# A change to a kernel

A Trainium2 kernel in raw Bass. Each change is traced through the code before it is run; then its result is given, and at the end why.

## The inputs

From the reference program:

~~~python
D_MODEL = 1024
BATCH = 1
SEQ = 256
DEPTH = 2
DEC_BATCH = 8
DEC_SEQ = 8
PAST_LEN = 2048
PAGE_SIZE = 128
HEAD_DIM = 64
N_HEADS = 8
N_KV_HEADS = 2
GROUP = N_HEADS // N_KV_HEADS
ATTN_DIM = N_HEADS * HEAD_DIM
KV_DIM = N_KV_HEADS * HEAD_DIM
WINDOW = 128
ATTN_SCALE = HEAD_DIM ** -0.5
CONV_DIM = 256
CONV_WIDTH = 3
N_MEM = 256
MEM_HEADS = 4
MEM_DIM = MEM_HEADS * HEAD_DIM
N_BRANCH = 3
IN_DIM = ATTN_DIM + 2 * KV_DIM + 3 * CONV_DIM + MEM_DIM + N_BRANCH * D_MODEL
D_FF = 2816
N_EXPERTS = 8
TOP_K = 2
N_DENSE = (DEPTH + 1) // 2
N_MOE = DEPTH // 2
ALPHA = (2 * DEPTH) ** 0.25
BETA = (8 * DEPTH) ** -0.25
LN_EPS = 1e-5
kernel_name = "hybrid_swa_sink_shortconv_memxattn_moe_deepnorm_step"
~~~

The reference program's inputs, by name, type and shape:

~~~text
x_prompt: float32 [1, 256, 1024]
x_sample: float32 [8, 8, 1024]
mem_prompt: float32 [1, 256, 1024]
cache_win_k: float32 [2, 8, 128, 2, 64]
cache_win_v: float32 [2, 8, 128, 2, 64]
cache_conv: float32 [2, 8, 2, 256]
cache_mem_k: float32 [2, 8, 256, 4, 64]
cache_mem_v: float32 [2, 8, 256, 4, 64]
w_in: float32 [2, 1024, 4864]
conv_w: float32 [2, 3, 256]
sink: float32 [2, 8]
p_attn: float32 [2, 512, 1024]
p_conv: float32 [2, 256, 1024]
p_mem: float32 [2, 256, 1024]
w_o: float32 [2, 1024, 1024]
w_mem_k: float32 [2, 1024, 256]
w_mem_v: float32 [2, 1024, 256]
ln1_g: float32 [2, 1024]
ln1_b: float32 [2, 1024]
ln2_g: float32 [2, 1024]
ln2_b: float32 [2, 1024]
ffn_w_gate: float32 [1, 1024, 2816]
ffn_w_up: float32 [1, 1024, 2816]
ffn_w_down: float32 [1, 2816, 1024]
router_w: float32 [1, 1024, 8]
router_b: float32 [1, 8]
exp_w_gate: float32 [1, 8, 1024, 2816]
exp_w_up: float32 [1, 8, 1024, 2816]
exp_w_down: float32 [1, 8, 2816, 1024]
~~~

## The kernel

This version passes the check below. Parts that the changes do not touch are left out, as marked.

~~~python
from contextlib import ExitStack
import concourse.bass as bass
from concourse import mybir
F32 = mybir.dt.float32
F32R = mybir.dt.float32r
BF16 = mybir.dt.bfloat16
I32 = mybir.dt.int32
U32 = mybir.dt.uint32
ALU = mybir.AluOpType
ACT = mybir.ActivationFunctionType
AX = mybir.AxisListType.X
P = 128
D = 1024
KD = D // P
# ... lines 15 to 18 left out
T = NP + NS
HD = 64
NEG = -1.0e30
SCALE = HD ** -0.5
# ... lines 23 to 29 left out
NE = 8
# ... lines 31 to 59 left out
        at, width = HIDDEN[h]
# ... lines 61 to 114 left out
    after = {0: [], 1: [("event", "memk", 0, 0)], 3: []}
# ... lines 116 to 128 left out
        after[w].sort(key=lambda x: 3 if x[0] == "event" and x[1] != "probs" else order[x[0]])
# ... lines 130 to 136 left out
EVENT_NO = {e: n for n, e in enumerate(EVENTS)}
# ... lines 138 to 147 left out
OUT_NO = {o: n for n, o in enumerate(OUTS)}
MEM_BORROWS = {OUT_NO["pmem", 3]: 6, OUT_NO["pmem", 4]: 7}
MEM_LAST = range(OUT_NO["pmem", 5], OUT_NO["pmem", KD - 1] + 1)
BEFORE_MEM = [e[1:] for w in sorted(SLOTS) if w < layer_units(0).index(("pmem", 0, 0)) for e in SLOTS[w] if e[0] == "event"][-1]
AFTER_MEM = EVENTS[EVENTS.index(BEFORE_MEM) + 1]
OUT_SIGNAL, _mid = {}, 0
for _k, _u in enumerate(layer_units(0)):
# ... lines 155 to 160 left out
MERGE_NO = {o: n for n, o in enumerate(MERGES)}
# ... lines 162 to 164 left out
def build_trunk(nc, A, O):
    with ExitStack() as ctx:
        base = (nc.sbuf_base + 63) // 64 * 64
        end = nc.sbuf_usable_end
        place = {"at": base}
        def at(name, shape, dt, offset):
            words = 1
            for s in shape[1:]:
                words *= s
            assert offset + 4 * words <= end, (name, offset + 4 * words - end)
            return nc.alloc_sbuf_tensor_at(name, shape, dt, offset=offset)
        def take(name, shape, dt=F32):
# ... lines 177 to 179 left out
            t = at(name, shape, dt, place["at"])
            place["at"] += (4 * words + 31) // 32 * 32
            return t
        def sem(name):
            return ctx.enter_context(nc.semaphore(name))
        ring_at = place["at"]
        raw = [at(f"raw{s}", [P, UNIT], F32, ring_at + 4 * UNIT * s) for s in range(RING)]
        low = [at(f"low{s}", [P, UNIT], F32R, ring_at + 4 * UNIT * s) for s in range(RING)]
        place["at"] = ring_at + 4 * UNIT * RING
        high = [take(f"high{s}", [P, UNIT], F32R) for s in range(HI_RING)]
        x_at = place["at"]
        x = take("x", [P, KD, T])
        ident = take("ident", [P, P])
        mean_of_at = place["at"]
# ... lines 194 to 196 left out
        vecs = take("vecs", [P, 76])
        sink_p = take("sink_p", [P, 2, 8])
        sink_s = take("sink_s", [P, 2, 2])
        small_at = place["at"]
        small = take("small", [P, 64])
        eps = take("eps", [P, 1])
        rb = take("rb", [NE, 1])
        std_at = place["at"]
        std = take("std", [P, T])
        iota_i = at("iota_i", [P, P], I32, place["at"] - 4 * T)
        ulast = take("ulast", [P, 2, 18])
        uout_at = place["at"]
        uout = take("uout", [18, 256])
        iota_f = take("iota_f", [P, P])
        row_i = take("row_i", [P, 4], I32)
        row_f = take("row_f", [P, 4])
# ... lines 213 to 218 stand in the diff
        gate = take("gate", [P, KD, T])
        sq_dense = at("sq_dense", [P, KD, T], F32, mix_at)
        merged = take("merged", [P, KD, T])
        hbc = at("hbc", [P, 6, T], F32, place["at"] - 4 * KD * T)
# ... lines 223 to 230 left out
        oah_at = place["at"]
# ... lines 232 to 240 left out
        mem_kT_at = place["at"]
# ... lines 242 to 246 left out
        wstage = at("wstage", [P, NB, P], F32, place["at"] - 4 * 3 * 2048)
        xstage = at("xstage", [P, 3, D], F32, mix_at)
        mstage = at("mstage", [P, 2, D], F32, mix_at + 12288)
# ... lines 250 to 258 left out
        stats = [at(f"stats{i}", [P, 6, T], F32, stats_at[i]) for i in range(2)]
        S1, S2, SQ, SHIFT, MU = 0, 1, 2, 4, 5
        POOL_TILES = (1, 2, 3, 4)
# ... lines 262 to 267 stand in the diff
        xtokh = take("xtokh", [P, 2, D], F32R)
        xtokl = take("xtokl", [P, 2, D], F32R)
        xsam = take("xsam", [P, D], F32R)
        xel = take("xel", [P, KD, 2 * P], F32R)
        acc = take("acc", [P, 3, D])
# ... lines 273 to 275 left out
        ygh_at = place["at"]
        ygh = take("ygh", [P, 2, D], F32R)
        ygl = take("ygl", [P, 2, D], F32R)
        slot = take("slot", [P, 2, 3 * P], F32R)
        logit = take("logit", [P, 3, NE])
# ... lines 281 to 284 left out
        oh1 = take("oh1", [P, 3, NE])
        oh2 = take("oh2", [P, 3, NE])
        chosen = take("chosen", [P, 3, NE])
        posm = take("posm", [P, 3, NE])
        gates = take("gates", [P, 3, ROUNDS * NE + 2])
        pos = take("pos", [P, 3, ROUNDS * NE + 2])
# ... lines 291 to 293 left out
        moe_end = place["at"]
        place["at"] = small_at
        chosenb = take("chosenb", [P, 3, NE], BF16)
# ... lines 297 to 300 left out
        assert place["at"] <= small_at + 256
# ... lines 302 to 304 left out
        rw = at("rw", [P, KD, NE], F32, uout_at + 768)
        place["at"] = moe_end
        yraw = [nc.alloc_sbuf_tensor_at(f"yraw{j}", [P, D], F32, offset=ygh_at + 4 * D * j) for j in range(2)]
        place_tmp, place_row, share = top[:, :, 0:2], top[:, :, 2:4], top[:, :, 4:6]
        place_idx, token_idx, rank_e, limit = topi[:, :, 0:2], topi[:, :, 2:4], chosen, cnt[:, 0:1]
        row_at = [rows_at + 4 * D * i for i in range(5)] + [rows_at]
        rows = [nc.alloc_sbuf_tensor_at(f"rows{i}", [P, D], F32, offset=o) for i, o in enumerate(row_at)]
        slots_in = [nc.alloc_sbuf_tensor_at(f"slots_in{j}", [P, D], F32, offset=rows_at + 4 * D * j) for j in range(2)]
        ybuf = nc.dram_tensor("ybuf", (ROUNDS * NE * P, D), F32).ap()
        xeh = at("xeh", [P, KD, 2 * P], F32R, x_at)
        onehot = at("onehot", [P, 3, 2, P], F32R, mean_of_at)
        logitT = at("logitT", [NE, T], F32, std_at)
        yout = at("yout", [P, 3, D], F32, scratch_at)
        junk = at("junk", [P, 3, D], F32, scratch_at + 4 * 3 * D)
        ext_at = end - 4 * UNIT * (RING_MOE - RING)
        ext_at -= ext_at % 64
        assert place["at"] <= ext_at, place["at"] - ext_at
# ... lines 322 to 324 left out
        gain = at("gain", [P, D], F32, ring_at + 4 * UNIT)
        shift = at("shift", [P, D], F32, ring_at + 4 * UNIT + 4 * D)
        low_moe = low + [at(f"low{s}", [P, UNIT], F32R, ext_at + 4 * UNIT * (s - RING))
                         for s in range(RING, RING_MOE)]
        ps = ctx.enter_context(nc.psum_tensor("ps", [P, 8, 512], F32))
        ps_sc = ps[:, 4:6, :].rearrange("p b (s w) -> p (b s) w", w=256)
        ps_tr = ps[:, 6:8, :]
        FIRST, BUSY, FOLD_SQ, FOLD_MEAN = 4, 5, 6, 7
        MEAN = (3, 0, 3)
# ... lines 334 to 339 stand in the diff
        lo_done = sem("lo_done")
        unit_done = sem("unit_done")
        zeroed = sem("zeroed")
# ... lines 343 to 348 left out
        ld_const = sem("ld_const")
# ... lines 350 to 386 left out
        centered_late = sem("centered_late")
# ... lines 388 to 394 left out
        centered = sem("centered")
# ... lines 396 to 398 left out
        rstd_mm = sem("rstd_mm")
        std_done = sem("std_done")
        rstd_done = sem("rstd_done")
        normed = sem("normed")
        xh_done = sem("xh_done")
        x_new = sem("x_new")
        x_done = sem("x_done")
        xl_done = sem("xl_done")
        ff_silu = sem("ff_silu")
        ff_h = sem("ff_h")
# ... lines 409 to 415 stand in the diff
        rt_exp = sem("rt_exp")
        rt_sel = sem("rt_sel")
# ... lines 418 to 464 left out
        START = [(bank, k % 3, 4 * (k // 3)) for k, bank in enumerate((2, 3, 4, 5, 6, 7))]
        START += [(bank, k // 2, 4 * (k % 2)) for k, bank in enumerate((4, 5, 6, 7))]
# ... lines 467 to 528 left out
        def _(sp):
# ... lines 530 to 554 left out
            def expert_unit(e, m):
                unit = EXPERT[m % NX]
                s = (m + MOE_FIRST) % RING_MOE
                if unit[0] == "d":
                    i = unit[1]
                    src = A["exp_w_down"][0][expert(e), 256 * i:256 * i + 256, :]
                    sp.dma_start(tiled(raw_moe[s], D), src.rearrange("o (k p) n -> p (o k) n", p=P)).then_inc(ld[s], 16)
# ... lines 562 to 595 left out
            sp.wait_ge(y_blank, 16 * ROUNDS * NE // 2)
# ... lines 597 to 604 left out
            for buf, name in ((gain, "ln2_g"), (shift, "ln2_b")):
                sp.dma_start(buf[:, :], A[name][1:2, :].to_broadcast([P, D])).then_inc(ld_gb, 16)
# ... lines 607 to 613 left out
        def _(pool):
# ... lines 615 to 622 left out
            pool.memset(mean_of[:, :], 1.0 / D).then_inc(const, 1)
# ... lines 624 to 648 left out
            for l in range(2):
                pool.dma_start(sink_p[:, l, :], A["sink"][l:l + 1, :].to_broadcast([P, 8])).then_inc(ld_const, 16)
                for kv in range(2):
                    for b in range(4):
# ... lines 653 to 655 left out
                        ).then_inc(ld_const, 16)
# ... lines 657 to 676 left out
            def centre(L):
                pool.wait_ge(mean_cp, L + 1)
                for f in POOL_TILES:
                    pool.tensor_tensor(x[:, f, :], x[:, f, :], stats[L % 2][:, MU, :], ALU.subtract).then_inc(centered, 1)
            for l in range(2):
# ... lines 682 to 718 left out
                if l == 1:
                    pool.dma_start(rw[:, :, :], A["router_w"][0].rearrange("(k p) e -> p k e", p=P)).then_inc(ld_const, 16)
                    pool.dma_start(rb[:, :], A["router_b"][0:1, :].rearrange("o e -> e o")).then_inc(ld_const, 16)
# ... lines 722 to 763 left out
        CONST_LOADS = 18 * 16
        @block.scalar
        def _(act):
            def hi(n):
# ... lines 768 to 773 left out
                act.activation(high[n % HI_RING][:, columns(n)], raw[n % RING][:, columns(n)], ACT.Copy).then_inc(hi_done, 1)
            def hi_moe(step, m):
# ... lines 776 to 778 left out
                act.activation(high[(N_DENSE + m) % HI_RING][:, :], raw_moe[s][:, :], ACT.Copy).then_inc(hi_done, 1)
            def start_part(k):
# ... lines 781 to 784 left out
                act.activation((xh if k < X_STARTS else mTh)[:, f:f + 4, t0:t0 + tn], src, ACT.Copy).then_inc(start_hi, 1)
            for h, done in ((0, first_hi), (1, hi_done)):
# ... lines 787 to 789 left out
                act.activation(high[0][:, HALVES[h]], raw[0][:, HALVES[h]], ACT.Copy).then_inc(done, 1)
            hi(1)
            act.wait_ge(const, CONSTS)
            def memory():
                for n, u in enumerate(MEM_UNITS):
                    hi(UNIT_OF[u] + AHEAD)
                    if n in (1, 2):
                        l = n - 1
                        act.wait_ge(mkT_tr, l + 1)
                        act.activation(mkT[:, l, :, :], ps[:, 4 + l, :].rearrange("p (a m) -> p a m", m=256),
                                       ACT.Copy).then_inc(mkT_cp, 1)
            def event_copy(l, e):
                kind, g, r = e
                act.wait_ge(tr_mm, l * N_EVENTS + EVENT_NO[e] + 1)
                if kind == "memk":
                    act.activation(mem_kT[:, 2 * r:2 * r + 2, :, :],
                                   ps_tr[:, :, :].rearrange("p b (a m) -> p b a m", m=256), ACT.Copy).then_inc(tr_cp, 1)
                elif kind == "kvtok":
# ... lines 808 to 811 left out
                    act.activation(uext[:, :, NP + 2:].rearrange("p f (b t) -> p f b t", t=TS + 2)[:, :, :, 0:2],
                                   ps_tr[:, 0, 384:416].rearrange("p (f b r) -> p f b r", f=2, r=2),
                                   ACT.Copy).then_inc(tr_cp, 1)
                elif kind == "conv":
                    act.activation(uout[:, :], ps_tr[0:18, 0, 0:256], ACT.Copy).then_inc(tr_cp, 1)
                elif kind == "wink":
                    act.activation(win_kT[:, :, :], ps_tr[:, :, :].rearrange("p b (s m) -> p (b s) m", m=P),
                                   ACT.Copy).then_inc(tr_cp, 1)
                else:
# ... lines 821 to 823 left out
                    if jk == "smem":
                        act.activation(pT[:, :, 0:128], ps_tr[:, :, 0:128], ACT.Copy).then_inc(tr_cp, 1)
                    elif jk == "pmem" or (jk == "pwin" and ji[0] == 1):
                        act.activation(pT[:, :, :], ps_tr[:, :, :], ACT.Copy).then_inc(tr_cp, 1)
                    elif jk == "pwin":
                        act.activation(pT[:, 0, :], ps_tr[:, 0, :], ACT.Copy).then_inc(tr_cp, 1)
                    else:
                        act.activation(pT[:, 0, :], ps_tr[:, 0, :], ACT.Copy)
                        act.activation(pT[0:64, 1, :], ps_tr[0:64, 1, :], ACT.Copy).then_inc(tr_cp, 1)
            def exps(l, j):
# ... lines 834 to 842 left out
                for g in range(n):
                    src, scale = (sc, 1.0) if win else (ps_sc, SCALE)
                    last = act.activation(sc[:, g, 0:w], src[:, g, 0:w], ACT.Exp, bias=small[:, 8 + g:9 + g],
                                          scale=scale, accum_out=small[:, 16 + g:17 + g])
# ... lines 847 to 849 left out
            def by_token(l, j):
                act.wait_ge(pvt_mm, 2 * l + JOBS[j][1] + 1)
                act.activation(otok[:, :], ps[:, 3, 0:256], ACT.Copy).then_inc(pvt_cp, 1)
            def o_copy(l, j):
                act.wait_ge(pv_mm, l * NJ + j + 1)
                for high_part, _, view, src in attention_out(j):
                    last = act.activation(view(high_part), src, ACT.Copy)
                last.then_inc(o_hi, 1)
            def z_copy(l, f):
                wait_out(act, l, ("z", f))
                src = ps[:, out_bank(l, OUT_NO[("z", f)]), 0:T]
                if 2 <= f < 6:
                    for a in range(2):
# ... lines 863 to 865 left out
                        act.activation(qT[to, g, :], src[of, 0:NP], ACT.Copy)
                        last = act.activation(qS[to, :, g, :], src[of, NP:T].rearrange("p (b t) -> p b t", t=TS), ACT.Copy)
                elif 6 <= f < 8:
                    last = act.activation(kvT[:, f - 6, :], src, ACT.Copy)
                elif 8 <= f < 14:
                    last = act.activation(hbc[:, f - 8, :], src, ACT.Copy)
                elif f < 2:
                    p = f
                    act.wait_ge(zeroed, 2 * l + 2)
                    act.activation(qmT[:, p, :], src[:, 0:NP], ACT.Copy)
                    for a in range(2):
                        h = slice(64 * a, 64 * a + 64)
                        last = act.activation(qm_diag[h, p, :, (2 * p + a) * 8:(2 * p + a) * 8 + 8],
                                              src[h, NP:T].rearrange("p (b t) -> p b t", t=8), ACT.Copy)
                else:
# ... lines 881 to 884 left out
                    last = act.activation(gate[:, g, :], src, ACT.Tanh, scale=0.5)
                last.then_inc(z_cp, 1)
            def first_mean(L):
                act.wait_ge(first_mm, L + 1)
                act.activation(stats[L % 2][:, SHIFT, :], ps[:, FIRST, 0:T], ACT.Copy, scale=4.0).then_inc(first_cp, 1)
            def square(L, f):
# ... lines 891 to 895 left out
                act.activation(stats[L % 2][:, SQ + f % 2, :], x[:, f, :], ACT.Square).then_inc(squared, 1)
            def layer_norm(L, split, vec):
                sq = sq_dense
# ... lines 899 to 902 left out
                square(L, KD - 1)
                act.wait_ge(var_done, L + 1)
# ... lines 905 to 915 stand in the diff
                    if split and f >= 3:
                        rounded(f - 1)
                if split:
                    rounded(KD - 1)
            def mixer(l):
                units = layer_units(l)
                for i, u in enumerate(units):
                    n = UNIT_OF[u]
                    hi(n + AHEAD)
                    if u[0] == "z":
# ... lines 926 to 929 left out
                        if i == BETWEEN_TILES:
                            continue
                        if u[2] == 9:
                            act.wait_ge(conv_done, l + 1)
                            act.activation(och[:, :, :], hbc[:, 4:6, :], ACT.Copy).then_inc(och_done, 1)
                    if l == 0 and i == 0:
                        for k in range(X_STARTS, len(START)):
                            start_part(k)
                        continue
# ... lines 939 to 949 left out
                    if u[0] == "pattn":
                        for f in range(4 * u[2], 4 * u[2] + 4):
                            act.wait_ge(merge_done, l * len(MERGES) + MERGE_NO[("pattn", f)] + 1)
                            act.activation(xh[:, f, :], merged[:, f, :], ACT.Copy, scale=0.5).then_inc(mh_done, 1)
# ... lines 954 to 960 left out
            for i in range(NBLK):
                for half in range(2):
                    hi(UNIT_OF[("fg" if half == 0 else "fu", 0, i)] + AHEAD)
                    if half == 0 and i >= 1:
                        act.wait_ge(ff_h, i)
                        act.activation(hTh[:, 2 * i - 2:2 * i, :], hfull[:, (i - 1) % 2, :, :], ACT.Copy).then_inc(ff_hi, 1)
# ... lines 967 to 972 left out
            act.activation(hTh[:, 2 * NBLK - 2:2 * NBLK, :], hfull[:, (NBLK - 1) % 2, :, :], ACT.Copy).then_inc(ff_hi, 1)
# ... lines 974 to 980 left out
            act.wait_ge(y_blank, 16 * ROUNDS * NE // 2)
# ... lines 982 to 984 left out
            def xtok_hi(k):
                t, half = k % 3, slice(512 * (k // 3), 512 * (k // 3) + 512)
                act.wait_ge(xt_mm, k + 1)
                if t < 2:
                    act.activation(xtokh[:, t, half], ps[:, XT_BANK[k], :], ACT.Copy).then_inc(xt_hi, 1)
                else:
                    act.activation(xsam[:, half], ps[:, XT_BANK[k], :], ACT.Copy).then_inc(xt_hi, 1)
            def gathered(first, c, bank=7, scale=1.0 / ALPHA):
                act.wait_ge(gath_mm, first + (c + 1))
                act.activation(xeh[:, 2 * c:2 * c + 2, :], ps[:, bank, :].rearrange("p (f s) -> p f s", s=2 * P),
                               ACT.Copy, scale=scale).then_inc(xe_hi, 1)
            def hidden_hi(at, h):
                tiles = HIDDEN[h][1] // P
# ... lines 998 to 1006 stand in the diff
            xtok_hi(5)
            def residual(k):
                half = slice(512 * (k // 3), 512 * (k // 3) + 512)
                act.wait_ge(xt_lo, k + 1)
                act.activation(acc[:, k % 3, half], ps[:, XT_BANK[k], :], ACT.Copy, scale=ALPHA).then_inc(acc_cp, 1)
# ... lines 1012 to 1020 left out
            act.activation(row_f[:, 2:3], eps[:, 0:1], ACT.Copy).then_inc(e_silu, 1)
            def pair_of_experts(step, before=0, first=False, final=False):
                act.activation(row_f[:, 3:4], eps[:, 0:1], ACT.Silu)
                for m in range(NPAIR):
# ... lines 1025 to 1035 left out
                    if n == NX - 1 and not final:
# ... lines 1037 to 1039 left out
                        act.activation(yraw[j][:, :], ps[:, 0:2, :].rearrange("p b n -> p (b n)"), ACT.Copy).then_inc(y_out, 1)
                    if n == NX - 1 and final:
# ... lines 1042 to 1044 left out
                        for h in LAST_PARTS[j]:
                            act.activation(ygh[:, j, h], ps[:, 0:2, :].rearrange("p b n -> p (b n)")[:, h], ACT.Copy,
                                           scale=gs[:, j:j + 1]).then_inc(y_hi, 1)
# ... lines 1048 to 1055 left out
            def total_of(t):
                act.wait_ge(acc_done, t + 4)
                act.activation(yout[:, t, :], acc[:, t, :], ACT.Copy, accum_out=stat[:, t, 0:1]).then_inc(sum_done, 1)
            def deviation(t):
                act.wait_ge(mean_done, t + 1)
                act.activation(junk[:, t, :], acc[:, t, :], ACT.Square, bias=stat[:, t, 1:2],
                               accum_out=stat[:, t, 2:3]).then_inc(sq_sum, 1)
                act.wait_ge(sq_sum, t + 1)
                act.activation(stat[:, t, 3:4], stat[:, t, 2:3], ACT.Sqrt, scale=1.0 / D, bias=eps[:, 0:1]).then_inc(sdev_done, 1)
# ... lines 1065 to 1071 left out
        def _(dve):
# ... lines 1073 to 1119 left out
            def memory():
# ... lines 1121 to 1128 left out
                dve.tensor_copy(vecs[:, :], ps[:, 7, 0:76]).then_inc(vconst, 1)
                dve.wait_ge(start_lo, X_STARTS)
                link(dve.tensor_tensor(x[:, :, :], xh[:, :, :].bitcast(F32), xl[:, :, :].bitcast(F32), ALU.add))
            def scores(l, j):
# ... lines 1133 to 1144 left out
                if l == 0 and JOBS[j] == ("pwin", (0, 0)):
                    dve.wait_ge(ld_const, CONST_LOADS)
                    link(dve.tensor_scalar(sink_p[:, :, :], sink_p[:, :, :], -1.0, None, ALU.mult))
                    link(dve.tensor_scalar(sink_s[:, :, :], sink_s[:, :, :], -1.0, None, ALU.mult))
                if kind == "pwin":
                    mask = mask_win[:, 256 - w:256].unsqueeze(1).to_broadcast([P, n, w])
                    nsink = sink_p[:, l, :].rearrange("p (a g) -> p a g", g=4)[:, :, 2 * idx[1]:2 * idx[1] + 2]
                    link(dve.scalar_tensor_tensor(sc[:, 0:n, 0:w], ps_sc[:, 0:n, 0:w], SCALE, mask, ALU.mult, ALU.add))
                else:
                    nsink = sink_s[:, l, :].unsqueeze(2).to_broadcast([P, 2, 2])
                    for kv in range(2):
                        link(dve.scalar_tensor_tensor(sc[:, 2 * kv:2 * kv + 2, 0:w], ps_sc[:, 2 * kv:2 * kv + 2, 0:w],
                                                      SCALE, mask_dec[:, :, :], ALU.mult, ALU.add))
# ... lines 1158 to 1162 left out
            def normalise(l, j):
# ... lines 1164 to 1167 left out
                if kind in ("pwin", "swin"):
                    link(dve.tensor_tensor(den, den, small[:, 24:28], ALU.add))
                link(dve.reciprocal(small[:, 20:20 + n], den))
                dve.tensor_tensor(sc[:, 0:n, 0:w], sc[:, 0:n, 0:w],
                                  small[:, 20:20 + n].unsqueeze(2).to_broadcast([P, n, w]), ALU.mult).then_inc(probs, 1)
# ... lines 1173 to 1177 left out
            def conv(l):
# ... lines 1179 to 1187 left out
                for f in range(2):
                    w = lambda j: vecs[:, 64 + 6 * l + 2 * j + f:65 + 6 * l + 2 * j + f]
                    for out, u in ((c_gate[:, f, 0:NP], lambda s: uext[:, f, s:s + NP]),
                                   (bt(c_gate)[:, f], lambda s: smp(s)[:, f])):
                        link(dve.tensor_scalar(out, u(0), w(0), None, ALU.mult))
                        link(dve.scalar_tensor_tensor(out, u(1), w(1), out, ALU.mult, ALU.add))
                        link(dve.scalar_tensor_tensor(out, u(2), w(2), out, ALU.mult, ALU.add))
# ... lines 1195 to 1200 left out
            def merge(l, kind, f):
                out = ps[:, out_bank(l, OUT_NO[(kind, f)]), 0:T]
                wait_out(dve, l, (kind, f))
                if kind == "pconv":
                    dve.scalar_tensor_tensor(merged[:, f, :], gate[:, f, :], 1.0, out,
                                             ALU.add, ALU.mult).then_inc(merge_done, 1)
                else:
                    link(dve.scalar_tensor_tensor(gate[:, f, :], gate[:, f, :], 1.0, out, ALU.add, ALU.mult))
                    dve.tensor_tensor(merged[:, f, :], merged[:, f, :], gate[:, f, :], ALU.add).then_inc(merge_done, 1)
# ... lines 1210 to 1213 left out
            def shift_first(L):
                dve.wait_ge(first_cp, L + 1)
                for f in range(2):
                    dve.tensor_tensor(x[:, f, :], x[:, f, :], stats[L % 2][:, SHIFT, :], ALU.subtract).then_inc(shifted, 1)
            def centre_late(L, f):
                if f == KD - 1:
                    dve.wait_ge(squared, KD * L + KD)
                dve.tensor_tensor(x[:, f, :], x[:, f, :], stats[L % 2][:, MU, :], ALU.subtract).then_inc(centered_late, 1)
            def shift_ahead(L, f):
                dve.scalar_tensor_tensor(x[:, f, :], x[:, f, :], ALPHA, stats[L % 2][:, SHIFT, :], ALU.mult, ALU.subtract
                                         ).then_inc(ahead, 1)
            def add_out(L, f, out):
                if f < 2:
                    dve.scalar_tensor_tensor(x[:, f, :], x[:, f, :], ALPHA, out, ALU.mult, ALU.add).then_inc(resid, 1)
                else:
                    dve.wait_ge(ahead, 6 * L + f - 1)
                    dve.tensor_tensor(x[:, f, :], x[:, f, :], out, ALU.add).then_inc(resid, 1)
# ... lines 1231 to 1236 stand in the diff
                link(dve.tensor_tensor(fold_sq, fold_mean, fold_mean, ALU.mult))
                dve.wait_ge(var_mm, L + 1)
                dve.tensor_tensor(fold_dev, ps[:, FOLD_SQ, 0:FOLD], fold_sq, ALU.subtract).then_inc(var_done, 1)
                dve.wait_ge(std_done, L + 1)
# ... lines 1241 to 1253 stand in the diff
                    if f < 2:
                        dve.wait_ge(x_new, 2 * L + f + 1)
                    dve.wait_ge(xh_done, KD * L + f + 1)
# ... lines 1257 to 1266 stand in the diff
                        low_part(f - 2)
                    if f < 2:
                        dve.wait_ge(normed, KD * L + f + 1)
                        dve.scalar_tensor_tensor(x[:, f, :], sq[:, f, :], vecs[:, vec + f:vec + f + 1],
                                                 vecs[:, vec + 16 + f:vec + 17 + f].to_broadcast([P, T]), ALU.mult, ALU.add
# ... lines 1272 to 1274 left out
                if vec is not None:
                    low_part(KD - 2)
                    low_part(KD - 1)
            def mixer(l):
                pending = None
                for i, u in enumerate(layer_units(l)):
                    if u[0] == "pattn":
# ... lines 1282 to 1290 left out
                        continue
# ... lines 1292 to 1298 left out
                    if l == 0 and i == 0:
                        continue
# ... lines 1301 to 1306 left out
                    if pending is not None:
# ... lines 1308 to 1319 left out
                    if u[0] == "wo":
# ... lines 1321 to 1324 left out
                        residual(l, 2 * u[2])
                        if u[2] == 1:
                            shift_ahead(2 * l, 4)
# ... lines 1328 to 1333 stand in the diff
            mixer(0)
            layer_norm(0, 0)
            def ffn_low(i):
# ... lines 1337 to 1367 left out
            dve.wait_ge(x_done, KD)
            dve.memset(pos[:, :, :], 1.0e6)
            dve.memset(gates[:, :, :], 0.0)
            def xtok_lo(k):
                t, half = k % 3, slice(512 * (k // 3), 512 * (k // 3) + 512)
                dve.wait_ge(xt_hi, k + 1)
                if t < 2:
                    dve.tensor_tensor(xtokl[:, t, half], ps[:, XT_BANK[k], :], xtokh[:, t, half].bitcast(F32),
                                      ALU.subtract).then_inc(xt_lo, 1)
# ... lines 1377 to 1383 stand in the diff
                last = dve.max(top[:, t, :], logit[:, t, :])
            link(last)
            dve.tensor_tensor(pair[:, :, 0:1], top[:, :, 1:2], top[:, :, 0:1], ALU.subtract).then_inc(rt_diff, 1)
# ... lines 1387 to 1390 left out
            experts = iota_f[:, 0:NE].unsqueeze(1).to_broadcast([P, 3, NE])
            wide = lambda a: a.to_broadcast([P, 3, NE])
            dve.tensor_tensor(oh1[:, :, :], experts, wide(topf[:, :, 0:1]), ALU.is_equal)
# ... lines 1394 to 1400 stand in the diff
            for k in range(ROUNDS):
                last = dve.tensor_scalar(pos[:, :, NE * k:NE * k + NE], posm[:, :, :], 65536.0 - 128.0 * k, None, ALU.add)
            link(last)
            def one_hot(step, times):
                dve.tensor_copy(pcur[:, :, :], pos[:, :, bass.ds(step * 2, 2)]).then_inc(pc_done, 1)
                dve.wait_ge(pc_done, times)
                slots = iota_f[:, :].unsqueeze(1).unsqueeze(1).to_broadcast([P, 3, 2, P])
                dve.tensor_tensor(onehot[:, :, :, :], slots, pcur[:, :, :].unsqueeze(3).to_broadcast([P, 3, 2, P]),
# ... lines 1409 to 1416 left out
            def tokens_lo(first, c, bank=7, scale=1.0 / ALPHA):
                dve.wait_ge(xe_hi, first + (c + 1))
# ... lines 1419 to 1425 stand in the diff
                tokens_lo(0, c, FIRST_BANK[c], 1.0)
            dve.memset(stat[:, 0, 0:1], 0.0).then_inc(e_h, 1)
            dve.memset(stat[:, 1, 0:1], 0.0).then_inc(e_lo, 1)
            def rounds():
                link(dve.tensor_scalar(cnt[:, 1:2], cnt[:, 0:1], 128.0, float(PAIRS), ALU.is_gt, ALU.mult))
                link(dve.tensor_scalar(cnt[:, 2:3], cnt[:, 0:1], 256.0, float(PAIRS), ALU.is_gt, ALU.mult))
                link(dve.tensor_tensor(cnt[:, 3:4], cnt[:, 1:2], cnt[:, 2:3], ALU.add))
                link(dve.tensor_scalar(cnt[:, 3:4], cnt[:, 3:4], float(PAIRS - 3), None, ALU.add))
                dve.tensor_copy(total_i[:, :], cnt[:, 3:4]).then_inc(rt_total, 1)
            def places():
                for i in range(2):
                    dve.tensor_copy(place_tmp[:, :, i:i + 1], topf[:, :, i:i + 1])
                    link(dve.tensor_tensor(rank_e[:, :, :], experts, wide(topf[:, :, i:i + 1]), ALU.is_equal))
                    link(dve.scalar_tensor_tensor(rank_e[:, :, :], posm[:, :, :], 65536.0, rank_e[:, :, :], ALU.add, ALU.mult))
                    link(dve.tensor_reduce(place_row[:, :, i], rank_e[:, :, :], AX, ALU.add))
                link(dve.scalar_tensor_tensor(place_tmp[:, :, :], place_tmp[:, :, :], 128.0, place_row[:, :, :], ALU.mult, ALU.add))
                for k in range(1, ROUNDS):
                    link(dve.tensor_scalar(rank_e[:, :, 0:2], place_row[:, :, :], 128.0 * k, 128.0 * (NE - 1), ALU.is_ge, ALU.mult))
                    link(dve.tensor_tensor(place_tmp[:, :, :], place_tmp[:, :, :], rank_e[:, :, 0:2], ALU.add))
                dve.tensor_copy(token_idx[:, :, :], place_tmp[:, :, :]).then_inc(token_placed, 1)
                link(dve.tensor_scalar(limit, cnt[:, 3:4], 256.0, 512.0, ALU.mult, ALU.add))
# ... lines 1447 to 1449 left out
            def shares():
                dve.wait_ge(rt_exp, 1)
                link(dve.tensor_scalar(pair[:, :, 2:3], pair[:, :, 1:2], 1.0, None, ALU.add))
# ... lines 1453 to 1458 left out
            def gate_table():
                dve.tensor_tensor(oh1[:, :, :], oh1[:, :, :], wide(pair[:, :, 2:3]), ALU.mult)
                link(dve.tensor_tensor(oh2[:, :, :], oh2[:, :, :], wide(pair[:, :, 3:4]), ALU.mult))
                for k in range(ROUNDS):
                    last = dve.tensor_tensor(gates[:, :, NE * k:NE * k + NE], oh1[:, :, :], oh2[:, :, :], ALU.add)
                link(last)
            def add_row(i):
# ... lines 1466 to 1468 left out
                link(dve.scalar_tensor_tensor(acc[0:tn, t, :], rows[i][0:tn, :], share[0:tn, t, i % 2:i % 2 + 1], acc[0:tn, t, :],
                                              ALU.mult, ALU.add))
# ... lines 1471 to 1479 left out
            def pair_of_experts(step, before=0, first=False, final=False, next_final=False):
                for m in range(NPAIR):
# ... lines 1482 to 1493 left out
                    if j == 0 and final and n - 1 == GATES_AFTER:
                        dve.wait_ge(slot_mm, 3)
                        dve.tensor_reduce(gs[:, :], ps[:, 7, 0:4].rearrange("p (j c) -> p j c", c=2), AX, ALU.add
# ... lines 1497 to 1529 left out
            def last_add(g):
                half = slice(512 * (g % 2), 512 * (g % 2) + 512)
                dve.wait_ge(fin_mm, LAST_ORDER.index(g) + 1)
                dve.tensor_tensor(acc[:, g // 2, half], acc[:, g // 2, half], ps[:, 2 + g, :], ALU.add).then_inc(acc_done, 1)
            def minus_mean(t):
                dve.wait_ge(sum_done, t + 1)
                dve.tensor_scalar(stat[:, t, 1:2], stat[:, t, 0:1], -1.0 / D, None, ALU.mult).then_inc(mean_done, 1)
# ... lines 1537 to 1559 left out
        def _(pe):
# ... lines 1561 to 1758 left out
            def first_sums(L):
                st = stats[L % 2]
                pe.wait_ge(summed, 5 * L + 5)
                mean_tile(MEAN[L], st[:, S1, :], True, False)
# ... lines 1763 to 1768 stand in the diff
                mean_tile(MEAN[L], x[:, KD - 2, :], False, False)
                fold_tile(FOLD_MEAN, x[:, KD - 2, :], False, False)
                pe.wait_ge(squared, KD * L + KD - 1)
                fold_tile(FOLD_SQ, st[:, SQ + KD % 2, :], False, False)
                pe.wait_ge(resid, KD * L + KD)
                fold_tile(FOLD_MEAN, x[:, KD - 1, :], False, True).then_inc(fold_mm, 1)
# ... lines 1775 to 1780 stand in the diff
                for g in range(4):
                    r = slice(32 * g, 32 * g + 1)
                    last = pe.matmul(rstd[:, g, :], mean_of[r, :], fold_rstd[r, :],
                                     start=True, stop=True)
                last.then_inc(rstd_mm, 1)
# ... lines 1786 to 1798 left out
            def mixer(l):
                for i, u in enumerate(layer_units(l)):
# ... lines 1801 to 1813 left out
                    else:
                        tiles, kn, width = [(u[0], f) for f in range(KD)], 2, D
# ... lines 1816 to 1842 left out
                    for m, tile in enumerate(() if side_by_side else tiles):
# ... lines 1844 to 1859 left out
                    if l == 0 and i == 0:
# ... lines 1861 to 1863 left out
                        continue
# ... lines 1865 to 1889 left out
            for i in range(1, NBLK):
                for half, kind in enumerate(("fg", "fu")):
# ... lines 1892 to 1918 left out
                        first_mean(1)
                last.then_inc(unit_done, 1)
# ... lines 1921 to 1931 stand in the diff
                    last = pe.matmul(ps[tn:P, bank, cols], columns, eye, start=True, stop=True)
# ... lines 1933 to 1946 stand in the diff
            pe.wait_ge(const, CONSTS + 2)
            for t, (t0, tn) in enumerate(TILES):
                out = ps[:, 1, 32 + NE * t:32 + NE * t + NE]
# ... lines 1950 to 1952 left out
            for t, (t0, tn) in enumerate(TILES):
                last = pe.matmul(ps[:, 1, 56:64], ones[0:tn, :], chosenb[0:tn, t, :], start=t == 0, stop=t == 2)
            last.then_inc(rt_rank, 1)
            for k in range(3, 6):
                token_major(k)
# ... lines 1958 to 1973 left out
            def slots_of(j):
                pe.wait_ge(oh_done, 2)
                for t, (t0, tn) in enumerate(TILES):
                    last = pe.transpose(ps[:, SLOT_BANK[j], t0:t0 + tn], onehot[0:tn, t, j, :].bitcast(F32), ident[0:tn, 0:tn])
                last.then_inc(slot_mm, 1)
            def gates_of():
                for j in range(2):
                    for t, (t0, tn) in enumerate(TILES):
# ... lines 1982 to 1996 left out
            def pair_of_experts(step, before=0, first=False, final=False):
                for m in range(NPAIR):
# ... lines 1999 to 2003 left out
                    if unit[0] == "d":
# ... lines 2005 to 2012 left out
                        for k in range(2):
                            tile = HID_TILE[h] + 2 * (i % 2) + k
                            for half in range(2):
                                c = slice(D * k + 512 * half, D * k + 512 * half + 512)
# ... lines 2017 to 2106 left out
~~~

## The check

Each version is built for the chip and then run in the instruction-level simulator with its race detector on. The run must end, and the outputs must be finite and agree with the reference within bounds. A version can fail by a data race, a semaphore race, a deadlock, NaN or inf, wrong values, a read of memory that it has not written, or a refusal by the build. The simulator fills memory that was never written with NaN and refuses most reads of bytes that still belong to an earlier tile.

## Change 1, to the kernel above

~~~diff
--- before.py
+++ after.py
@@ -213,6 +213,9 @@
         scratch_at = place["at"]
         xh = take("xh", [P, KD, T], F32R)
         xl = take("xl", [P, KD, T], F32R)
+        scores_at = place["at"]
+        rwg = at("rwg", [P, KD, NE], F32, scores_at)
+        router_bias = at("router_bias", [NE, 1], F32, scores_at + 256)
         mkT = take("mkT", [P, 2, 2, 256])
         mv = take("mv", [P, 2, 2, 256])
         mix_at = place["at"]
@@ -262,6 +265,7 @@
         OWN_TILES = (0, 5, 6, 7)
         KEEP_BUSY = 2
         FOLD = T // 4
+        rscale = stats[0][:, S1, :]
         fold_mean, fold_sq, fold_dev, fold_rstd = (std[:, FOLD * i:FOLD * i + FOLD] for i in range(4))
         place["at"] = scratch_at
         rows_at = place["at"]
@@ -334,6 +338,7 @@
         rstd = ps[:, 4:8, 0:FOLD]
         def by_fold(tile):
             return tile.rearrange("p (g c) -> p g c", c=FOLD)
+        LOGIT_TILES = (0, 1, 5, 2, 6, 3, 7, 4)
         DOWN_BANK = (4, 5, 6, 7, 0, 1, 2, 3)
         ld = [sem(f"loaded{s}") for s in range(RING_MOE)]
         hi_done = sem("hi_done")
@@ -409,7 +414,12 @@
         ff_hi = sem("ff_hi")
         ff_lo = sem("ff_lo")
         down_mm = sem("down_mm")
+        rwg_done = sem("rwg_done")
+        rb_mm = sem("rb_mm")
+        rb_done = sem("rb_done")
+        rscale_done = sem("rscale_done")
         rt_mm = sem("rt_mm")
+        rt_scaled = sem("rt_scaled")
         rt_bias = sem("rt_bias")
         rt_tr = sem("rt_tr")
         rt_diff = sem("rt_diff")
@@ -905,11 +915,18 @@
                 act.activation(fold_dev, fold_dev, ACT.Sqrt, bias=eps[:, 0:1]).then_inc(std_done, 1)
                 act.wait_ge(mean_mm, L + 1)
                 act.activation(stats[L % 2][:, MU, :], ps[:, MEAN[L], 0:T], ACT.Copy).then_inc(mean_cp, 1)
+                if not split:
+                    act.wait_ge(rb_mm, 1)
+                    act.activation(router_bias[:, :], ps[0:NE, 2, 1:2], ACT.Identity, bias=rb[:, 0:1]).then_inc(rb_done, 1)
+                    act.wait_ge(rstd_mm, L + 1)
+                    act.activation(by_fold(rscale), rstd, ACT.Copy, scale=float(D)).then_inc(rscale_done, 1)
                 def rounded(f):
                     act.wait_ge(x_full, (KD - 2) * L + f - 1)
                     act.activation(xh[:, f, :], x[:, f, :], ACT.Copy).then_inc(xh_done, 1)
                 for f in range(KD):
                     act.wait_ge(normed, KD * L + f + 1)
+                    if not split:
+                        act.wait_ge(rt_mm, LOGIT_TILES.index(f) + 1)
                     g, b = vecs[:, vec + f:vec + f + 1], vecs[:, vec + 16 + f:vec + 17 + f]
                     out, done = (x, x_done) if not split else (xh, xh_done) if f < 2 else (x, x_full)
                     act.activation(out[:, f, :], sq[:, f, :], ACT.Identity, scale=g, bias=b).then_inc(done, 1)
@@ -998,9 +1015,6 @@
                 act.wait_ge(e_tr, at + (h + 1))
                 act.activation(heh[:, HID_TILE[h]:HID_TILE[h] + tiles, :],
                                ps[:, 6, 0:P * tiles].rearrange("p (f s) -> p f s", s=P), ACT.Copy).then_inc(e_hi, 1)
-            act.wait_ge(rt_mm, 1)
-            act.wait_ge(ld_const, CONST_LOADS + 32)
-            act.activation(logitT[:, :], ps[0:NE, 0, 0:T], ACT.Identity, bias=rb[:, 0:1]).then_inc(rt_bias, 1)
             for k in range(5):
                 xtok_hi(k)
             hi_moe(0, AHEAD)
@@ -1231,6 +1245,13 @@
             def residual(l, f):
                 wait_out(dve, l, ("wo", f))
                 add_out(2 * l, f, ps[:, out_bank(l, OUT_NO[("wo", f)]), 0:T])
+            def scaled_logits():
+                dve.wait_ge(rt_mm, KD)
+                dve.wait_ge(rscale_done, 1)
+                dve.tensor_tensor(logitT[:, :], ps[0:NE, 0, 0:T], rscale[0:NE], ALU.mult).then_inc(rt_scaled, 1)
+                dve.wait_ge(rt_scaled, 1)
+                dve.wait_ge(rb_done, 1)
+                dve.tensor_scalar(logitT[:, :], logitT[:, :], router_bias[:, 0:1], None, ALU.add).then_inc(rt_bias, 1)
             def layer_norm(L, vec):
                 dve.wait_ge(fold_mm, L + 1)
                 link(dve.tensor_copy(fold_mean, ps[:, FOLD_MEAN, 0:FOLD]))
@@ -1241,13 +1262,19 @@
                 dve.reciprocal(fold_rstd, fold_dev).then_inc(rstd_done, 1)
                 dve.wait_ge(mean_cp, L + 1)
                 centre_late(L, OWN_TILES[0])
-                dve.wait_ge(rstd_mm, L + 1)
+                if vec is None:
+                    for f in OWN_TILES[1:]:
+                        centre_late(L, f)
+                dve.wait_ge(*((rscale_done, 1) if L == 2 else (rstd_mm, L + 1)))
                 sq = sq_dense
                 def normal(f):
                     if f in POOL_TILES:
                         dve.wait_ge(centered, len(POOL_TILES) * L + POOL_TILES.index(f) + 1)
                     else:
                         dve.wait_ge(centered_late, len(OWN_TILES) * L + OWN_TILES.index(f) + 1)
+                    if L == 2:
+                        dve.tensor_tensor(sq[:, f, :], x[:, f, :], rscale, ALU.mult).then_inc(normed, 1)
+                        return
                     dve.scalar_tensor_tensor(by_fold(sq[:, f, :]), by_fold(x[:, f, :]), float(D), rstd, ALU.mult, ALU.mult
                                              ).then_inc(normed, 1)
                 def low_part(f):
@@ -1257,10 +1284,12 @@
                     dve.tensor_tensor(xl[:, f, :], x[:, f, :], xh[:, f, :].bitcast(F32), ALU.subtract).then_inc(xl_done, 1)
                 for f in range(KD):
                     normal(f)
+                    if vec is None:
+                        if f == 4:
+                            scaled_logits()
+                        continue
                     if 2 <= f < 2 + len(OWN_TILES) - 1:
                         centre_late(L, OWN_TILES[f - 1])
-                    if vec is None:
-                        continue
                     if f == 2:
                         low_part(1)
                     if f >= 4:
@@ -1328,6 +1357,10 @@
                             shift_ahead(2 * l, 5)
                         if u[2] == 2:
                             shift_ahead(2 * l, 6)
+                        if l == 1 and u[2] == 3:
+                            dve.wait_ge(ld_const, CONST_LOADS + 32)
+                            dve.tensor_tensor(rwg[:, :, :], rw[:, :, :], vecs[:, 8:16].unsqueeze(2).to_broadcast([P, KD, NE]),
+                                              ALU.mult).then_inc(rwg_done, 1)
                         residual(l, 2 * u[2] + 1)
                         if u[2] == 2:
                             shift_ahead(2 * l, 7)
@@ -1377,7 +1410,6 @@
                 else:
                     dve.tensor_tensor(xsam[64:128, half], ps[64:128, XT_BANK[k], :], xsam[64:128, half].bitcast(F32),
                                       ALU.subtract).then_inc(xt_lo, 1)
-            xtok_lo(0)
             dve.wait_ge(rt_tr, 1)
             link(dve.tensor_copy(logit[:, :, :], ps[:, 1, 0:24].rearrange("p (t e) -> p t e", e=NE)))
             for t in range(3):
@@ -1394,7 +1426,7 @@
             link(dve.tensor_tensor(oh2[:, :, :], experts, wide(topf[:, :, 1:2]), ALU.is_equal))
             link(dve.tensor_tensor(chosen[:, :, :], oh1[:, :, :], oh2[:, :, :], ALU.add))
             dve.tensor_copy(chosenb[:, :, :], chosen[:, :, :]).then_inc(rt_sel, 1)
-            xtok_lo(1)
+            xtok_lo(0)
             dve.wait_ge(rt_rank, 1)
             ranks = ps[:, 1, 32:56].rearrange("p (t e) -> p t e", e=NE)
             link(dve.scalar_tensor_tensor(posm[:, :, :], chosen[:, :, :], -65536.0, ranks, ALU.mult, ALU.add))
@@ -1419,7 +1451,7 @@
                 dve.scalar_tensor_tensor(xel[:, 2 * c:2 * c + 2, :], ps[:, bank, :].rearrange("p (f s) -> p f s", s=2 * P), scale,
                                          xeh[:, 2 * c:2 * c + 2, :].bitcast(F32), ALU.mult, ALU.subtract).then_inc(xe_lo, 1)
             one_hot(0, 1)
-            for k in range(2, 6):
+            for k in range(1, 6):
                 xtok_lo(k)
             link(dve.tensor_reduce(cnt[:, 0:1], ps[:, 1, 56:64], AX, ALU.max))
             for c in range(4):
@@ -1763,6 +1795,11 @@
                 fold_tile(FOLD_MEAN, st[:, S1, :], True, False)
                 pe.wait_ge(sq_summed, 5 * L + 5)
                 fold_tile(FOLD_SQ, st[:, S2, :], True, False)
+            def router_shift():
+                pe.wait_ge(ld_const, CONST_LOADS + 32)
+                for k in range(KD):
+                    last = pe.matmul(ps[0:NE, 2, 0:2], rw[:, k, :], vecs[:, 8 + k:25 + k:16], start=k == 0, stop=k == KD - 1)
+                last.then_inc(rb_mm, 1)
             def layer_norm(L):
                 st = stats[L % 2]
                 pe.wait_ge(resid, KD * L + KD - 1)
@@ -1775,6 +1812,8 @@
                 pe.wait_ge(squared, KD * L + KD)
                 fold_tile(FOLD_SQ, st[:, SQ + (KD - 1) % 2, :], False, True).then_inc(var_mm, 1)
                 mean_tile(MEAN[L], x[:, KD - 1, :], False, True).then_inc(mean_mm, 1)
+                if L == 2:
+                    router_shift()
                 for k in range(KEEP_BUSY):
                     mean_tile(BUSY, st[:, S1, :], True, True)
                 pe.wait_ge(rstd_done, L + 1)
@@ -1921,11 +1960,14 @@
             layer_norm(1)
             mixer(1)
             layer_norm(2)
-            pe.wait_ge(ld_const, CONST_LOADS + 32)
-            for k in range(KD):
-                pe.wait_ge(x_done, k + 1)
-                last = pe.matmul(ps[0:NE, 0, 0:T], rw[:, k, :], x[:, k, :], start=k == 0, stop=k == KD - 1)
-            last.then_inc(rt_mm, 1)
+            pe.wait_ge(rwg_done, 1)
+            for n, f in enumerate(LOGIT_TILES):
+                if f in POOL_TILES:
+                    pe.wait_ge(centered, len(POOL_TILES) * 2 + POOL_TILES.index(f) + 1)
+                else:
+                    pe.wait_ge(centered_late, len(OWN_TILES) * 2 + OWN_TILES.index(f) + 1)
+                pe.matmul(ps[0:NE, 0, 0:T], rwg[:, f, :], x[:, f, :], start=n == 0, stop=n == KD - 1).then_inc(rt_mm, 1)
+            pe.wait_ge(x_done, 4)
             def turn(bank, cols, columns, tn, eye):
                 last = pe.transpose(ps[0:tn, bank, cols], columns, eye)
                 if tn < P:
@@ -1933,14 +1975,16 @@
                 return last
             def token_major(k):
                 t0, tn = TILES[k % 3]
+                if k == 3:
+                    pe.wait_ge(x_done, KD)
                 for f in range(4):
                     last = turn(XT_BANK[k], slice(P * f, P * f + P), x[:, 4 * (k // 3) + f, t0:t0 + tn], tn, ident[:, :])
                 last.then_inc(xt_mm, 1)
-            token_major(0)
             pe.wait_ge(rt_bias, 1)
             for t, (t0, tn) in enumerate(TILES):
                 last = turn(1, slice(NE * t, NE * t + NE), logitT[:, t0:t0 + tn], tn, ident[0:NE, 0:NE])
             last.then_inc(rt_tr, 1)
+            token_major(0)
             token_major(1)
             token_major(2)
             pe.wait_ge(rt_sel, 1)
~~~

### Trace

**1. The hunks in order.**
- `rwg` [128,8,8] and `router_bias` [8,1] alias the start of `mkT`.
- `rscale` aliases `stats[0][:, S1, :]`.
- `LOGIT_TILES` and five semaphores are added (`rwg_done`, `rb_mm`, `rb_done`, `rscale_done`, `rt_scaled`).
- ACT `layer_norm`: with `not split` it writes `router_bias` from bank 2 and `rscale` from banks 4 to 7, and waits on `rt_mm` before each overwrite of `x`.
- The ACT bias over `logitT` is removed, with its waits on `rt_mm` and `ld_const`.
- DVE: `scaled_logits`; earlier centring; `normal` for L == 2 uses `rscale`; the `rwg` product sits in the last `wo` unit of layer 1; `xtok_lo(0)` and `xtok_lo(1)` move later.
- PE: `router_shift` into bank 2; logits from centred `x` into bank 0; `x_done` waits of 4 and KD; `token_major(0)` moves after `rt_tr`.

**2. Algebra.** The old logit is `rw·(g·xc·r + b) + rb`. The new one sums `rw·g` against centred `x`, multiplies by `rscale`, and adds `rw·b + rb`. `rstd` comes from one row of `mean_of` (1/1024) times `fold_rstd`, so it is r/1024, and `scale=float(D)` restores r. The ACT form reads gain at `vec + f` and shift at `vec + 16 + f`. With vec = 8 for this norm, gains are columns 8 to 15, as `vecs[:, 8:16]` takes, and shifts 24 to 31. The slice `8 + k:25 + k:16` gives columns 8+k and 24+k: for k=0, 8 and 24; for k=7, 15 and 31. Output column 1 therefore holds `rw·b`, the column that ACT reads. The ACT call with its `vec` is left out, but 16-column spacing and `vecs` width 76 with conv at 64 agree with 8. The values match up to fp32 rounding.

**3. Memory of `rwg`.** T is 256+64 = 320. `xh` and `xl` take 10240 bytes each, so `scores_at` is scratch+20480. `rwg` covers 20480 to 20736 and `router_bias` 20736 to 20740, inside `mkT` (4096 bytes). Can a layer-1 PE read of `mkT` still be running when DVE writes `rwg`? The write stands in unit `wo` 3, after `residual(l, 2 * u[2])`, whose `wait_out` is met by PE for tile 6. The Trainium skill's tensor engine page says matmuls complete in program order, so the earlier attention reads have finished. In the MoE overlay, `xtokh` is 0 to 8192, `xtokl` to 16384, `xsam` to 20480 and `xel` to 28672. Only `xel` meets `rwg`. DVE writes it in `tokens_lo`, after its own `rt_mm` KD wait, and after its wait on `rt_tr`, which PE raises behind `rt_bias`, the increment on DVE's own use of `router_bias`; ordered.

**4. Source of `rwg`.** DVE waits `ld_const` at CONST_LOADS + 32 before reading `rw`. The two Pool loads under `if l == 1` supply the 32. Could Pool reach them only after something that waits for `resid` 24? That would be a cycle, since DVE does `residual` 7 after this wait. Lines 682 to 718 and 722 to 763 are left out; nothing printed places Pool's sums before the load. Open, and noted as a risk.

**5. PE, L = 2.** `layer_norm(2)` waits `resid` 24, so every `wo` result has been taken out by DVE, including any in bank 2. `router_shift` opens and closes its own group there (k=0 start, k=7 stop) with the moving operand 2 wide. ACT waits `rb_mm` 1 before reading bank 2. Then come KEEP_BUSY twice on bank 5, `rstd_done` 3, four rstd matmuls, and `rstd_mm` 3. No wait on `rwg_done` precedes these, so no cycle with DVE.

**6. ACT and `rscale`.** Are PE reads of `st[:, S1, :]` finished before ACT overwrites it? The last are the two busy tiles, before the rstd matmuls; `rstd_mm` 3 comes after both. DVE and Pool read `MU`, another plane. What else lies at `stats_at[0]` is left out. DVE waits `rscale_done` 1 before `normal(0)`. The ACT source spans four banks; PE then goes to bank 0, and its next bank use behind `x_done` 4 follows the ACT read. No collision with 4 to 7.

**7. DVE centring.** The order is tile 0, then 5, 6, 7, giving `centered_late` 9, 10, 11, 12, which fits `OWN_TILES.index(f) + 1` added to 8. The branch `continue` skips the old centring at f = 2, 3, 4, so no tile is centred twice. Are ACT squares and PE sums of these tiles done? DVE passed `var_mm` 3 (PE having waited `squared` 24) and `mean_cp` 3, which follows `mean_mm`. Closed.

**8. Logit loop.** n=0 tile 0 waits `centered_late` 9; n=1 tile 1 `centered` 9; n=2 tile 5 `centered_late` 10; n=7 tile 4 `centered` 12. The matmuls raise `rt_mm` to 8. ACT overwrites tile 0 at `rt_mm` 1, tile 3 at 6, tile 4 at 8, tile 7 at 7: each after its PE read. DVE's own read of `x` is covered by `normed`. At f=4 DVE waits `rt_mm` 8; that needs centred tiles, all produced already by DVE and Pool, and `rwg_done`, which DVE raised in the last `wo` unit of layer 1. No cycle: ACT needs `normed` 20 and `rt_mm` 8 for tile 4, both reachable.

**9. `scaled_logits`.** `ps[0:8,0]` times `rscale[0:NE]` is one PSUM and one SBUF input on 8 partitions, legal. `logitT` aliases the fold statistics, whose last reader is PE's rstd matmul, behind `rscale_done`. The in-place add waits `rt_scaled` 1, needed because the vector page says a same-engine read after write is unsafe, and `rb_done` 1. `rt_bias` has one increment, as PE expects.

**10. Tail.** PE waits `x_done` 4, then `rt_bias`, transposes into bank 1, and raises `rt_tr`. `token_major(0..2)` reads tiles 0 to 3, finished. k=3 waits `x_done` 8 before tiles 4 to 7. XT_BANK is left out, yet by the `rt_bias` wait ACT has left bank 2 and DVE bank 0. DVE waits `rt_tr`, computes selection, raises `rt_sel`, then `xtok_lo(0)` needs `xt_hi` 1 from ACT's `xtok_hi(0)`, which follows `token_major(0)`, and PE issues that before waiting `rt_sel`. `xtok_lo(1..5)` follow `one_hot(0,1)`; `xt_lo` still counts 1 to 6 in order. ACT's `xtok_hi(3)` needs PE past `rt_sel`, raised before any DVE wait on ACT beyond `rt_exp`-free code. The removed ACT wait on `rt_mm` is replaced by the per-tile ones, and `ld_const` reaches `rb` through `rb_mm`.

**11. Weighing.** No printed line leads to a failure. The riskiest new access is ACT's overwrite of `S1` by `rscale`, closed by `act.wait_ge(rstd_mm, L + 1)`. The main residue is the Pool position of the `rw` load, where an unseen wait could give a deadlock; the unseen aliases of `stats[0]` come next. The forecast is a pass.

Verdict before the run: it passes the check (chance of passing: 75 in 100).

### Result

The version passed the check. It also gave the right result on a Trainium2 chip.

## Why change 1 passed

A near version failed with a data race:

~~~text
PsumBankConflict: PSUM bank conflict (core 0): DVE READ(ps) and the earlier Activation READ(ps) both use PSUM bank 4, partitions 0-31, and nothing orders them: the earlier instruction is Activation instruction #469 and engine DVE is only synchronized with Activation instructions through #467.
Prior Instruction I-3338 : ACT Activation wait:S[rstd_mm]>=3 out=[dt.float32@rscale8_85_set:[[320, 8], [1, 320]]] in=[dt.float32@ps_set+2048:[[4096, 8], [512, 4], [1, 80]], 0, 1024, 0] func=ActivationFunctionType.Copy  update:S[rscale8_done]++1
[cut]
~~~

From that version to this one:

~~~diff
--- before.py
+++ after.py
@@ -216,6 +216,5 @@
         scores_at = place["at"]
         rwg = at("rwg", [P, KD, NE], F32, scores_at)
-        rscale8 = at("rscale8", [NE, T], F32, scores_at + 256)
-        router_bias = at("router_bias", [NE, 1], F32, scores_at + 256 + 4 * T)
+        router_bias = at("router_bias", [NE, 1], F32, scores_at + 256)
         mkT = take("mkT", [P, 2, 2, 256])
         mv = take("mv", [P, 2, 2, 256])
@@ -267,4 +266,5 @@
         KEEP_BUSY = 2
         FOLD = T // 4
+        rscale = stats[0][:, S1, :]
         fold_mean, fold_sq, fold_dev, fold_rstd = (std[:, FOLD * i:FOLD * i + FOLD] for i in range(4))
         place["at"] = scratch_at
@@ -418,5 +418,5 @@
         rb_mm = sem("rb_mm")
         rb_done = sem("rb_done")
-        rscale8_done = sem("rscale8_done")
+        rscale_done = sem("rscale_done")
         rt_mm = sem("rt_mm")
         rt_scaled = sem("rt_scaled")
@@ -920,5 +920,5 @@
                     act.activation(router_bias[:, :], ps[0:NE, 2, 1:2], ACT.Identity, bias=rb[:, 0:1]).then_inc(rb_done, 1)
                     act.wait_ge(rstd_mm, L + 1)
-                    act.activation(by_fold(rscale8), rstd[0:NE], ACT.Copy, scale=float(D)).then_inc(rscale8_done, 1)
+                    act.activation(by_fold(rscale), rstd, ACT.Copy, scale=float(D)).then_inc(rscale_done, 1)
                 def rounded(f):
                     act.wait_ge(x_full, (KD - 2) * L + f - 1)
@@ -1248,6 +1248,6 @@
             def scaled_logits():
                 dve.wait_ge(rt_mm, KD)
-                dve.wait_ge(rscale8_done, 1)
-                dve.tensor_tensor(logitT[:, :], ps[0:NE, 0, 0:T], rscale8[:, :], ALU.mult).then_inc(rt_scaled, 1)
+                dve.wait_ge(rscale_done, 1)
+                dve.tensor_tensor(logitT[:, :], ps[0:NE, 0, 0:T], rscale[0:NE], ALU.mult).then_inc(rt_scaled, 1)
                 dve.wait_ge(rt_scaled, 1)
                 dve.wait_ge(rb_done, 1)
@@ -1266,5 +1266,5 @@
                     for f in OWN_TILES[1:]:
                         centre_late(L, f)
-                dve.wait_ge(rstd_mm, L + 1)
+                dve.wait_ge(*((rscale_done, 1) if L == 2 else (rstd_mm, L + 1)))
                 sq = sq_dense
                 def normal(f):
@@ -1273,4 +1273,7 @@
                     else:
                         dve.wait_ge(centered_late, len(OWN_TILES) * L + OWN_TILES.index(f) + 1)
+                    if L == 2:
+                        dve.tensor_tensor(sq[:, f, :], x[:, f, :], rscale, ALU.mult).then_inc(normed, 1)
+                        return
                     dve.scalar_tensor_tensor(by_fold(sq[:, f, :]), by_fold(x[:, f, :]), float(D), rstd, ALU.mult, ALU.mult
                                              ).then_inc(normed, 1)
~~~

The easiest place to break is the read of `rstd`, which is `ps[:, 4:8, 0:FOLD]`. In the near version ACT read `rstd[0:NE]` into `rscale8`, while DVE waited only `dve.wait_ge(rstd_mm, L + 1)` and then read `rstd` itself in the `scalar_tensor_tensor` of `normal`. Both engines were released by the same matmul and nothing ordered one after the other. The message says so: DVE READ and Activation READ of bank 4, partitions 0-31, with the Activation read waiting `S[rstd_mm]>=3`. Two reads suffice: the PSUM page says reads against reads on one bank and quadrant collide, at any address.

Here ACT is the only reader of `rstd` at L == 2. It copies all 128 partitions to SBUF, `act.activation(by_fold(rscale), rstd, ACT.Copy, scale=float(D))`, and DVE waits `(rscale_done, 1) if L == 2` and multiplies by `rscale` in SBUF, with an early `return` before the old PSUM read. The new target, plane `S1` of `stats[0]`, is safe from PE's busy reads: `rstd_mm` rises on matmuls issued after them, and matmuls complete in program order.

The trace in hindsight. The forecast was right. Steps 5 and 6 decided it: `rscale_done` before `normal(0)`, and `rstd_mm` before `S1` is overwritten. The trace noted that ACT's source "spans four banks" but asked only about PE's later writes; it never asked whether DVE still reads those banks, the very hazard of the near version, though it recorded the wait that closes it.

Step 4's doubt over Pool's `rw` load and the unseen other users of `stats[0]` are settled for the simulator by the pass. Steps 2, 4, 6 and 10 rested in part on left-out lines: the ACT call's `vec`, Pool's waits, `stats_at`, `XT_BANK`. Step 10's "`rt_exp`-free code" is unclear wording that proves nothing about ACT's progress. Counts recomputed (`resid` 24, `centered_late` 9 to 12, `rt_mm` 1, 6, 7, 8) agree, but step 8's `normed` 20 for tile 4 is wrong: `KD * L + f + 1` is 21; the order it argues for is unchanged. Step 3's "Only `xel` meets `rwg`" is also false, since `junk` covers scratch+12288 to scratch+24576; it does no harm, because `junk` is written only in `deviation`, in the final norm, long after PE has read `rwg`.

To carry over. When a change gives a second engine a read of a PSUM tile that one matmul semaphore releases, check that the two readers are ordered with each other and not only with the matmul, since two reads of one bank and quadrant also collide.
